# A change to a kernel

A Trainium2 kernel in Tile for eight cores. Each change is traced through the code before it is run; then its result is given, and at the end why.

## The inputs

From the reference program:

~~~python
D_MODEL = 1024
BATCH = 1
SEQ = 512
DEPTH = 1
LRU_WIDTH = D_MODEL
LRU_BLOCKS = 8
LRU_BLOCK_W = LRU_WIDTH // LRU_BLOCKS
LRU_CONV = 4
LRU_C = 8.0
HG_EXPAND = 128
HG_HEADS = D_MODEL // HG_EXPAND
HG_KDIM = HG_HEADS * HG_EXPAND
HG_VHEAD = D_MODEL // HG_HEADS
HG_VDIM = HG_HEADS * HG_VHEAD
HG_CHUNK = 32
D_FF = 2816
FFN_CONV = 3
EPS = 1e-6
IN_SPLITS = (LRU_WIDTH, LRU_WIDTH, HG_KDIM, HG_KDIM, HG_VDIM, HG_VDIM, D_MODEL, D_MODEL)
D_IN = LRU_WIDTH * 2 + HG_KDIM * 2 + HG_VDIM * 2 + D_MODEL * 2
kernel_name = "hybrid_rglru_hgrn2_convffn"
_drawn_inputs = setup_float32
def setup_float32(seed: int = 0) -> dict:
    key = jax.random.key(0)
    ks = jax.random.split(key, 24)
    f32 = jnp.float32
    def nrm(k, shape, fan_in):
        return jax.random.normal(k, shape, f32) * (fan_in ** -0.5)
    def gain(k, shape):
        return 1.0 + 0.02 * jax.random.normal(k, shape, f32)
    def bias(k, shape):
        return 0.02 * jax.random.normal(k, shape, f32)
    u = jax.random.uniform(ks[9], (DEPTH, LRU_WIDTH), f32, 0.9, 0.999)
    s = u ** (1.0 / LRU_C)
    lru_lambda = jnp.log(s) - jnp.log1p(-s)
    return {
        "x": jax.random.normal(ks[0], (BATCH, SEQ, D_MODEL), f32),
        "norm_pre_mix": gain(ks[1], (DEPTH, D_MODEL)),
        "w_in": nrm(ks[2], (DEPTH, D_MODEL, D_IN), D_MODEL),
        "conv_a_w": nrm(ks[3], (DEPTH, LRU_CONV, LRU_WIDTH), LRU_CONV),
        "conv_a_b": bias(ks[4], (DEPTH, LRU_WIDTH)),
        "lru_wa": nrm(ks[5], (DEPTH, LRU_BLOCKS, LRU_BLOCK_W, LRU_BLOCK_W), LRU_BLOCK_W),
        "lru_ba": bias(ks[6], (DEPTH, LRU_WIDTH)),
        "lru_wx": nrm(ks[7], (DEPTH, LRU_BLOCKS, LRU_BLOCK_W, LRU_BLOCK_W), LRU_BLOCK_W),
        "lru_bx": bias(ks[8], (DEPTH, LRU_WIDTH)),
        "lru_lambda": lru_lambda,
        "hg_lb_logits": 0.1 * jax.random.normal(ks[10], (DEPTH + 1, HG_KDIM), f32),
        "hg_norm_g": gain(ks[11], (DEPTH, HG_VDIM)),
        "w_branch_a": nrm(ks[12], (DEPTH, LRU_WIDTH, D_MODEL), LRU_WIDTH),
        "w_branch_b": nrm(ks[13], (DEPTH, HG_VDIM, D_MODEL), HG_VDIM),
        "w_out": nrm(ks[14], (DEPTH, D_MODEL, D_MODEL), D_MODEL),
        "norm_post_mix": gain(ks[15], (DEPTH, D_MODEL)),
        "norm_pre_ffn": gain(ks[16], (DEPTH, D_MODEL)),
        "w_up": nrm(ks[17], (DEPTH, D_MODEL, 2 * D_FF), D_MODEL),
        "conv_f_w": nrm(ks[18], (DEPTH, FFN_CONV, 2 * D_FF), FFN_CONV),
        "conv_f_b": bias(ks[19], (DEPTH, 2 * D_FF)),
        "w_down": nrm(ks[20], (DEPTH, D_FF, D_MODEL), D_FF),
        "norm_post_ffn": gain(ks[21], (DEPTH, D_MODEL)),
    }
def setup_float32(seed=0):
    import zlib
    import numpy as np
    out = dict(_drawn_inputs(seed))
    spreads = {}
    factors = {'lru_ba': 64.0,
     'lru_bx': 44.114,
     'hg_norm_g': 4.029,
     'norm_post_mix': 3.454,
     'norm_pre_ffn': 3.422,
     'conv_f_b': 3.471,
     'norm_post_ffn': 16.291}
    for name, (base, spread) in spreads.items():
        noise = np.random.default_rng([zlib.crc32(name.encode()), seed]).standard_normal(out[name].shape)
        drawn = base * np.exp(spread * noise) if base else spread * noise
        out[name] = __import__('jax').numpy.asarray(drawn.astype(out[name].dtype))
    for name, factor in factors.items():
        out[name] = (out[name] * factor).astype(out[name].dtype)
    return out
def setup_inputs():
    return {k: jnp.asarray(v).astype(jnp.bfloat16) for k, v in setup_float32(0).items()}
~~~

## The kernel

This version passes the check below.

~~~python
import math
from concourse import mybir
import concourse.bass as bass
BF = mybir.dt.bfloat16
F32 = mybir.dt.float32
A = mybir.ActivationFunctionType
ALU = mybir.AluOpType
ET = mybir.EngineType
EPS = 1e-6
G8 = [list(range(8))]
FF = 2816
FC = FF // 8
AXES = ("core_a", "core_b", "hbm")
def input_shard_spec():
    return {
        "conv_a_w": (None, None, AXES),
        "conv_a_b": (None, AXES),
        "lru_wa": (None, AXES, None, None),
        "lru_ba": (None, AXES),
        "lru_wx": (None, AXES, None, None),
        "lru_bx": (None, AXES),
        "lru_lambda": (None, AXES),
        "hg_lb_logits": (None, AXES),
        "hg_norm_g": (None, AXES),
        "w_branch_a": (None, None, AXES),
    }
def kernel(tc, ins, outs):
    nc = tc.nc
    out = outs[0]
    with tc.sbuf_pool(name="sb", bufs=1) as sb, tc.psum_pool(name="psA", bufs=3) as pA, tc.psum_pool(
        name="psB", bufs=5
    ) as pB, tc.sbuf_pool(name="rg", bufs=15) as rg, tc.sbuf_pool(name="rb", bufs=12) as rb_:
        pid = nc.sync.partition_id()
        with tc.manual_schedule(engines={ET.PE, ET.Activation, ET.DVE, ET.Pool, ET.SP}):
            _body(nc, tc, ins, out, sb, rg, rb_, pA, pB, pid)
def _body(nc, tc, ins, out, sb, rg, rb_, pA, pB, pid):
    act, dve, pool, pe, sp = nc.scalar, nc.vector, nc.gpsimd, nc.tensor, nc.sync
    def S(name, shape, dt=F32, tag=None):
        if tag is None and dt == F32 and math.prod(shape[1:]) == 512:
            return rg.tile(shape, dt, name=name, tag="ring")
        if tag is None and dt == BF and math.prod(shape[1:]) == 512 and name not in ("ones", "att_sb", "kT0", "kT1"):
            return rb_.tile(shape, dt, name=name, tag="ringb")
        if tag is None:
            return sb.tile(shape, dt, name=name)
        return sb.tile(shape, dt, name=name, tag=tag)
    def PA(name, shape, dt=F32):
        return pA.tile(shape, dt, name=name, tag="A")
    def PB(name, shape, dt=F32):
        return pB.tile(shape, dt, name=name, tag="B")
    x = ins["x"][0]
    xt = S("xt", [128, 4, 1024], BF, tag="xt")
    pr = S("pr", [11, 128], BF)
    dve.memset(pr[:], 0.0)
    prgx = S("prgx", [8, 128], BF)
    act.dma_start(out=prgx[:], in_=ins["norm_pre_mix"][0].rearrange("(k p) -> k p", p=128))
    act.dma_start(out=pr[0:4, :], in_=ins["conv_a_w"][0])
    act.dma_start(out=pr[4:5, :], in_=ins["conv_a_b"][:, :])
    act.dma_start(out=pr[5:6, :], in_=ins["lru_ba"][:, :])
    act.preload_act_table_set("natural_log_exp_and_others")
    xv = x.rearrange("(i p) c -> p i c", p=128)
    for h in range(2):
        sp.dma_start(out=xt[:, :, h * 512 : h * 512 + 512], in_=xv[:, :, h * 512 : h * 512 + 512])
    w_in = ins["w_in"][0]
    wga = S("wga", [128, 8, 8, 128], BF, tag="wgt")
    wg = {g: wga[:, g] for g in range(8)}
    chain = []
    def dep(d, on, why):
        tc.add_manual_dep(
            d.ins, on.ins.name,
            mybir.DependencyInfo(mybir.DependencyClass.Sync, mybir.DependencyReason.DATA), reason=why,
        )
    def paced(dma, depth, gate=None):
        chain.append(dma)
        if depth and len(chain) > depth:
            dep(dma, chain[-1 - depth], "pace")
        if gate is not None:
            dep(dma, gate, "gate")
        return dma
    def load_w(g, h0=0, h1=8):
        paced(sp.dma_start(
            out=wg[g][:, h0:h1],
            in_=w_in[h0 * 128 : h1 * 128, bass.ds(pid * 128 + g * 1024, 128)].rearrange("(k p) c -> p k c", p=128),
        ), 0)
    load_w(0, 0, 4)
    load_w(0, 4, 8)
    load_w(3)
    lwa = S("lwa", [128, 128], BF)
    lwx = S("lwx", [128, 128], BF)
    load_w(2)
    sp.dma_start(out=lwa[:], in_=ins["lru_wa"][0, 0])
    sp.dma_start(out=lwx[:], in_=ins["lru_wx"][0, 0])
    for g in (4, 1, 5, 6, 7):
        load_w(g)
    w_a = S("w_a", [128, 8, 128], BF)
    sp.dma_start(out=w_a[:], in_=ins["w_branch_a"][0].rearrange("(k p) c -> p k c", p=128))
    xm = S("xm", [64, 1024], BF)
    sp.dma_start(out=xm[:], in_=x[bass.ds(pid * 64, 64), :])
    prc = S("prc", [8, FC], BF)
    cfw = ins["conv_f_w"][0].rearrange("t (v c) -> t v c", v=2)
    for t in range(3):
        sp.dma_start(out=prc[t * 2 : t * 2 + 2], in_=cfw[t, :, bass.ds(pid * FC, FC)])
    cfb = ins["conv_f_b"][0].rearrange("(v c) -> v c", v=2)
    sp.dma_start(out=prc[6:8], in_=cfb[:, bass.ds(pid * FC, FC)])
    w_b = S("w_b", [128, 8, 1024], BF, tag="wb")
    w_o = S("w_o", [128, 8, 1024], BF)
    for h in range(8):
        paced(sp.dma_start(out=w_b[:, h], in_=ins["w_branch_b"][0, h * 128 : h * 128 + 128]), 5)
    w_ov = ins["w_out"][0].rearrange("(k p) c -> p k c", p=128)
    def load_wo(h0, h1, gate=None):
        for h in range(h0, h1):
            k, c = slice(h % 4 * 2, h % 4 * 2 + 2), slice(h // 4 * 512, h // 4 * 512 + 512)
            paced(sp.dma_start(out=w_o[:, k, c], in_=w_ov[:, k, c]), 5, gate)
            gate = None
    load_wo(0, 2)
    w_up = S("w_up", [128, 8, 2, FC], BF, tag="wgt")
    def load_up(v, gate=None):
        for h in range(2):
            paced(sp.dma_start(
                out=w_up[:, h * 4 : h * 4 + 4, v],
                in_=ins["w_up"][0, h * 512 : h * 512 + 512, bass.ds(pid * FC + v * FF, FC)].rearrange(
                    "(k p) c -> p k c", p=128
                ),
            ), 4, gate)
            gate = None
    w_d = [S(f"w_d{j}", [128, 8, 1024], BF, tag="wb" if j == 0 else None) for j in range(3)]
    wdv = ins["w_down"][0].rearrange("(r q) c -> q r c", q=FC)
    FT = [(0, 128), (128, 128), (256, 96)]
    def load_wd(js, gate=None, h0=0, h1=4):
        for j in js:
            o, n = FT[j]
            for h in range(h0, h1):
                paced(
                    sp.dma_start(out=w_d[j][0:n, h * 2 : h * 2 + 2], in_=wdv[o : o + n, h * 2 : h * 2 + 2, :]), 3, gate
                )
                gate = None
    ident = S("ident", [128, 128], BF)
    pool.memset(ident[:], 1.0)
    pool.affine_select(
        out=ident[:], in_=ident[:], pattern=[[1, 128]], compare_op=ALU.is_equal, fill=0.0, base=0, channel_multiplier=-1
    )
    for dst, n in (
        (pr[6:7, :], ins["lru_bx"][:, :]), (pr[7:8, :], ins["lru_lambda"][:, :]), (pr[8:10, :], ins["hg_lb_logits"][:, :]),
        (pr[10:11, :], ins["hg_norm_g"][:, :]),
    ):
        pool.dma_start(out=dst, in_=n)
    pr2 = S("pr2", [24, 128], BF)
    for i, n in enumerate(("norm_post_mix", "norm_pre_ffn", "norm_post_ffn")):
        pool.dma_start(out=pr2[i * 8 : i * 8 + 8, :], in_=ins[n][0].rearrange("(k p) -> k p", p=128))
    idf = S("idf", [128, 128])
    ones = S("ones", [128, 512], BF)
    dve.memset(ones[:], 1.0)
    cst = S("cst", [128, 4])
    dve.memset(cst[:, 0:1], EPS)
    dve.memset(cst[:, 1:2], 1e-18)
    dve.memset(cst[:, 2:3], math.log(0.5))
    eps_b, tiny_b, lnh_b = cst[:, 0:1], cst[:, 1:2], cst[:, 2:3]
    dve.tensor_copy(idf[:], ident[:])
    att_sb = S("att_sb", [128, 512], BF)
    mask = S("mask", [128, 128], BF)
    pool.memset(mask[:], 1.0)
    pool.affine_select(
        out=mask[:], in_=mask[:], pattern=[[1, 128]], compare_op=ALU.is_ge, fill=0.0, base=0, channel_multiplier=-1
    )
    pool.memset(mask[0:64, 64:128], 0.0)
    pool.memset(att_sb[:], 0.0)
    kT = S("kT0", [128, 4, 128], BF)
    vz = [S(f"vz{e}", [128, 4, 128], BF, tag=f"vz{e}") for e in range(2)]
    for e in range(2):
        pool.memset(vz[e][(1 - e) * 64 : (2 - e) * 64], 0.0)
    xaz = S("xaz", [128, 515], BF)
    pool.memset(xaz[:, 0:3], 0.0)
    yaR = [S(f"yaR{h}", [128, 8, 256], BF) for h in range(2)]
    zaR = S("zaR", [128, 8, 64], BF, tag="zaR")
    sbR = S("sbR", [128, 8, 64], BF, tag="sbR")
    ybR = S("ybR", [128, 8, 64], BF, tag="ybR")
    h2R = [S(f"h2R{h}", [128, 8, 256], BF) for h in range(2)]
    yRs = [S(f"yR{j}", [128, 8, 64], BF, tag=f"yR{j}") for j in range(3)]
    finR = S("finR", [64, 8, 1024], BF)
    warm = PA("warm", [128, 512])
    for i in range(6):
        pe.matmul(warm[:], lhsT=ones[:, 0:128], rhs=ones[:], start=True, stop=True)
    outs_ = [yaR[0][:], yaR[1][:], zaR[:], sbR[:], ybR[:], h2R[0][:], h2R[1][:], yRs[0][:], yRs[1][:], yRs[2][0:96], finR[:]]
    col = tc.collective(replica_groups=G8, shared_outs=outs_, sems=11)
    cc = col.__enter__()
    cs = cc.sems
    a2a_pat = dict(rearrange="R p S t -> S p R t")
    ag_pat = dict(repeat="R p f -> S p R f")
    def send_a2a(dst, src, sem):
        cc.remote_dma_broadcast_einops(dst, src, remote_sem=cs[sem], **a2a_pat)
        cc.wait_inc(cs[sem], 16, acquire=[dst])
    def send_ag(dst, src, sem):
        cc.remote_dma_broadcast_einops(dst, src, remote_sem=cs[sem], **ag_pat)
        cc.wait_inc(cs[sem], 16, acquire=[dst])
    ss = S("ss", [128, 2, 4])
    sr = S("sr", [128, 4])
    junk = S("junk", [128, 512], BF)
    junk2 = S("junk2", [128, 512], BF)
    rst = S("rst", [128, 4])
    xT = S("xT", [128, 8, 512], BF, tag="xT")
    xTp = [PB(f"xTp{c}", [128, 2, 512], BF) for c in range(4)]
    prm = S("prm", [128, 11])
    gx = S("prg", [128, 8])
    prgp = PA("prgp", [128, 8], BF)
    prp = PA("prp", [128, 11], BF)
    pe.transpose(prgp[:], prgx[:], ident[0:8, 0:8])
    dve.tensor_copy(gx[:], prgp[:])
    def square(h, i, eng):
        sl = xt[:, i, h * 512 : h * 512 + 512]
        if eng is act:
            act.activation(junk[:], sl, A.Square, accum_out=ss[:, h, i : i + 1])
        else:
            dve.scalar_tensor_tensor(
                out=junk2[:], in0=sl, scalar=1.0, in1=sl, op0=ALU.mult, op1=ALU.mult, accum_out=ss[:, h, i : i + 1]
            )
    sp_ = S("sp_", [128, 12])
    for h in range(2):
        for k in range(h * 4, h * 4 + 4):
            for i in range(4):
                pe.transpose(
                    xTp[k // 2][:, k % 2, i * 128 : (i + 1) * 128], xt[:, i, k * 128 : (k + 1) * 128], ident[:]
                )
        if h == 1:
            pe.transpose(prp[:], pr[:], ident[0:11, 0:11])
        for k in range(h * 4, h * 4 + 4):
            if k == 6:
                dve.tensor_copy(prm[:], prp[:])
            dve.tensor_scalar(
                out=xT[:, k], in0=xTp[k // 2][:, k % 2], scalar1=gx[:, k : k + 1], scalar2=None, op0=ALU.mult
            )
        for i in range(4):
            square(h, i, act if (h, i) != (1, 3) else dve)
    dve.tensor_tensor(out=sr[:], in0=ss[:, 0], in1=ss[:, 1], op=ALU.add)
    act.activation(sr[:], sr[:], A.Ln, scale=1.0 / 1024, bias=eps_b)
    act.activation(rst[:], sr[:], A.Exp, scale=-0.5)
    xas = S("xas", [128, 512])
    def proj(name, w, mids=(), src=None):
        p = PA(name, [128, 512])
        mids = dict(mids)
        for k in range(8):
            pe.matmul(p[:], lhsT=w[:, k], rhs=(xT if src is None else src)[:, k], start=k == 0, stop=k == 7)
            if k in mids:
                mids[k]()
        return p
    xa = proj("xa", wg[0])
    act.activation(xas[:], xa[:], A.Copy)
    act.activation(sp_[:, 0:1], prm[:, 7:8], A.Abs)
    act.activation(sp_[:, 1:2], sp_[:, 0:1], A.Exp, scale=-1.0)
    act.activation(sp_[:, 2:3], sp_[:, 1:2], A.Ln, bias=1.0)
    act.preload_act_table_set("exp_and_others")
    cd = S("cd", [128, 4, 128], BF, tag="cd")
    for j in range(4):
        pool.tensor_scalar(out=cd[:, j], in0=ident[:], scalar1=prm[:, j : j + 1], scalar2=1.0, op0=ALU.mult, op1=ALU.mult)
    dve.tensor_scalar(out=sp_[:, 3:4], in0=prm[:, 7:8], scalar1=-1.0, scalar2=0.0, op0=ALU.mult, op1=ALU.max)
    dve.tensor_tensor(out=sp_[:, 6:7], in0=prm[:, 8:9], in1=prm[:, 9:10], op=ALU.subtract)
    dve.tensor_scalar(out=sp_[:, 10:12], in0=prm[:, 5:7], scalar1=0.5, scalar2=None, op0=ALU.mult)
    hgn = S("hgn", [128, 1])
    dve.tensor_scalar(out=hgn[:], in0=prm[:, 10:11], scalar1=0.5, scalar2=None, op0=ALU.mult)
    dve.tensor_tensor(out=sp_[:, 3:4], in0=sp_[:, 3:4], in1=sp_[:, 2:3], op=ALU.add)
    dve.tensor_scalar(out=sp_[:, 4:5], in0=sp_[:, 3:4], scalar1=-4.0, scalar2=None, op0=ALU.mult)
    dve.tensor_scalar(out=sp_[:, 5:6], in0=sp_[:, 3:4], scalar1=4.0, scalar2=None, op0=ALU.mult)
    sc2, nsc2 = sp_[:, 4:5], sp_[:, 5:6]
    act.activation(sp_[:, 6:7], sp_[:, 6:7], A.Tanh, scale=0.5)
    rbp = PB("rbp", [128, 4, 128])
    def rbp_mm():
        for i in range(4):
            pe.matmul(
                rbp[:, i], lhsT=rst[:, i : i + 1].to_broadcast([128, 128]), rhs=idf[:], start=True, stop=True,
                skip_group_check=True,
            )
    fz = proj("fz", wg[3], {4: rbp_mm})
    rbx = S("rbx", [128, 512], tag="rbx")
    rbpf = rbp[:].rearrange("p a b -> p (a b)")
    dve.tensor_tensor(out=xaz[:, 3:515], in0=xas[:], in1=rbpf, op=ALU.mult)
    dve.tensor_copy(rbx[:], rbpf)
    fzz = S("fzz", [128, 512])
    dve.tensor_tensor(out=fzz[:], in0=fz[:], in1=rbx[:], op=ALU.mult)
    rbb = S("rbb", [128, 512], BF, tag="rbb")
    act.activation(rbb[:], rbx[:], A.Copy)
    thf = S("thf", [128, 512])
    dve.tensor_scalar(out=sp_[:, 7:8], in0=sp_[:, 6:7], scalar1=-0.25, scalar2=0.25, op0=ALU.mult, op1=ALU.add)
    dve.tensor_scalar(out=sp_[:, 8:9], in0=sp_[:, 7:8], scalar1=-1.0, scalar2=None, op0=ALU.mult)
    dve.tensor_scalar(out=sp_[:, 9:10], in0=sp_[:, 7:8], scalar1=-1.0, scalar2=1.0, op0=ALU.mult, op1=ALU.add)
    Bc, nBc, Ac = sp_[:, 7:8], sp_[:, 8:9], sp_[:, 9:10]
    xcp = PB("xcp", [128, 512])
    for j in range(4):
        pe.matmul(xcp[:], lhsT=cd[:, j], rhs=xaz[:, j : j + 512], start=j == 0, stop=j == 3)
    rp = PB("rp", [128, 512])
    ip = PB("ip", [128, 512])
    xcb = S("xcb", [128, 512], BF)
    xTn = S("xTn", [128, 8, 512], BF, tag="xt")
    def xn(eng, k):
        eng.tensor_tensor(out=xTn[:, k], in0=xT[:, k], in1=rbb[:], op=ALU.mult)
    xn(dve, 0)
    act.activation(xcb[:], xcp[:], A.Identity, bias=prm[:, 4:5])
    act.activation(thf[:], fzz[:], A.Tanh, scale=0.5)
    def ri_mm():
        pe.matmul(rp[:], lhsT=lwa[:], rhs=xcb[:], start=True, stop=True)
        pe.matmul(ip[:], lhsT=lwx[:], rhs=xcb[:], start=True, stop=True)
    q = proj("q", wg[2], {4: ri_mm})
    thr = S("thr", [128, 512])
    act.activation(thr[:], rp[:], A.Tanh, scale=0.5, bias=sp_[:, 10:11])
    a = S("a", [128, 512])
    act.activation(a[:], thr[:], A.Exp, scale=sc2, bias=sc2)
    thi = S("thi", [128, 512])
    act.activation(thi[:], ip[:], A.Tanh, scale=0.5, bias=sp_[:, 11:12])
    T = S("T", [128, 512])
    act.activation(T[:], thr[:], A.Tanh, scale=nsc2, bias=nsc2)
    act.preload_act_table_set("natural_log_exp_and_others")
    f = S("f", [128, 512])
    dve.tensor_scalar(out=f[:], in0=thf[:], scalar1=Bc, scalar2=Ac, op0=ALU.mult, op1=ALU.add)
    for k in range(1, 5):
        xn(dve, k)
    kk = S("kk", [128, 512])
    a2 = S("a2", [128, 512])
    xn(pool, 5)
    pool.tensor_scalar(out=kk[:], in0=thf[:], scalar1=nBc, scalar2=Bc, op0=ALU.mult, op1=ALU.add)
    xn(pool, 6)
    pool.tensor_tensor(out=a2[:], in0=a[:], in1=a[:], op=ALU.mult)
    xn(pool, 7)
    qz = S("qz", [128, 512])
    dve.tensor_tensor(out=qz[:], in0=q[:], in1=rbx[:], op=ALU.mult)
    uu = S("uu", [128, 512])
    dve.scalar_tensor_tensor(out=uu[:], in0=thi[:], scalar=1.0, in1=xcb[:], op0=ALU.add, op1=ALU.mult)
    dve.scalar_tensor_tensor(out=a2[:], in0=a2[:], scalar=1.0, in1=T[:], op0=ALU.add, op1=ALU.mult)
    lf = S("lf", [128, 512])
    th = [slice(0, 256), slice(256, 512)]
    for c in th:
        act.activation(lf[:, c], f[:, c], A.Ln)
    act.activation(a2[:], a2[:], A.Ln, bias=tiny_b)
    act.activation(a2[:], a2[:], A.Exp, scale=0.5, bias=lnh_b)
    pool.tensor_tensor(out=uu[:], in0=uu[:], in1=a2[:], op=ALU.mult)
    v = PA("v", [128, 4, 128])
    for i in range(4):
        for k in range(8):
            pe.matmul(
                v[:, i], lhsT=xT[:, k, i * 128 : (i + 1) * 128], rhs=wg[4][:, k],
                start=(i == 0 and k == 0), stop=(i == 3 and k == 7), skip_group_check=True,
            )
    vt = S("vt", [128, 4, 128], BF)
    dve.tensor_tensor(out=vt[:], in0=v[:], in1=rst[:].unsqueeze(2).to_broadcast([128, 4, 128]), op=ALU.mult)
    for e in range(2):
        pool.tensor_copy(vz[e][e * 64 : e * 64 + 64], vt[e * 64 : e * 64 + 64])
    Gc = S("Gc", [128, 8, 64])
    Gf = Gc[:].rearrange("p a b -> p (a b)")
    for c in th:
        dve.tensor_tensor_scan(
            out=Gf[:, c], data0=ones[:, c], data1=lf[:, c], initial=0.0 if c.start == 0 else Gf[:, 255:256],
            op0=ALU.mult, op1=ALU.add,
        )
    gd = S("gd", [128, 8, 64])
    for h in range(2):
        n = slice(h * 4, h * 4 + 4)
        dve.tensor_tensor(
            out=gd[:, n], in0=Gc[:, n], in1=Gc[:, n, 31:32].to_broadcast([128, 4, 64]), op=ALU.subtract
        )
    Ad = S("Ad", [128, 7])
    An = S("An", [128, 8])
    dve.memset(An[:, 7:8], 0.0)
    dve.tensor_tensor(out=Ad[:], in0=Gc[:, 1:8, 31], in1=Gc[:, 0:7, 31], op=ALU.subtract)
    Fi = S("Fi", [128, 512])
    Fq = S("Fq", [128, 512])
    gdf = gd[:].rearrange("p a b -> p (a b)")
    for c in th:
        act.activation(Fi[:, c], gdf[:, c], A.Exp, scale=-1.0)
    act.activation(Fq[:], gdf, A.Exp)
    act.activation(An[:, 0:7], Ad[:], A.Exp)
    act.preload_act_table_set("gelu_apprx_tanh_and_others")
    AnE = S("AnE", [128, 64, 8], tag="AnE")
    pool.tensor_copy(AnE[:], An[:].unsqueeze(1).to_broadcast([128, 64, 8]))
    ga = proj("ga", wg[1], src=xTn)
    og = proj("og", wg[5], src=xTn)
    ktb = S("ktb", [128, 512], BF)
    for c in th:
        dve.tensor_tensor(out=ktb[:, c], in0=kk[:, c], in1=Fi[:, c], op=ALU.mult)
    qtb = S("qtb", [128, 512], BF)
    dve.tensor_tensor(out=qtb[:], in0=qz[:], in1=Fq[:], op=ALU.mult)
    kTp = PB("kTp", [128, 4, 128], BF)
    att = PB("att", [128, 4, 128])
    dS = [PB(f"dS{h}", [128, 64, 8]) for h in range(2)]
    def kT_mm():
        for i in range(4):
            pe.transpose(kTp[:, i], ktb[:, i * 128 : (i + 1) * 128], ident[:])
        dve.tensor_copy(kT[:], kTp[:])
    def att_mm():
        for i in range(4):
            c = slice(i * 128, (i + 1) * 128)
            pe.matmul(att[:, i], lhsT=ktb[:, c], rhs=qtb[:, c], start=True, stop=True, skip_group_check=True)
    def dS_mm():
        for h in range(2):
            for n in range(8):
                i, e = n // 2, n % 2
                pe.matmul(
                    dS[h][:, :, n], lhsT=kT[:, i], rhs=vz[e][:, i, h * 64 : h * 64 + 64], start=True, stop=True,
                    skip_group_check=True,
                )
    gA = proj("gA", wg[6], {0: kT_mm, 2: att_mm, 4: dS_mm}, src=xTn)
    attv = att_sb[:].rearrange("p (a b) -> p a b", a=4)
    act.activation(attv, att[:], A.Copy)
    pool.affine_select(
        out=attv, in_=attv, pattern=[[0, 4], [1, 128]], compare_op=ALU.is_ge, fill=0.0, base=0, channel_multiplier=-1
    )
    pool.memset(attv[0:64, :, 64:128], 0.0)
    gel = S("gel", [128, 512], BF)
    act.activation(gel[:], ga[:], A.Gelu_apprx_tanh)
    tho = S("tho", [128, 512])
    act.activation(tho[:], og[:], A.Tanh, scale=0.5)
    thA = S("thA", [128, 512])
    act.activation(thA[:], gA[:], A.Tanh, scale=0.5)
    act.preload_act_table_set("natural_log_exp_and_others")
    hh = S("hh", [128, 512], BF)
    dve.tensor_tensor_scan(out=hh[:], data0=a[:], data1=uu[:], initial=0.0, op0=ALU.mult, op1=ALU.add)
    U = S("U", [128, 128, 8], BF)
    ya = [S(f"ya{h}", [128, 256], BF) for h in range(2)]
    for h in range(2):
        dve.tensor_tensor_scan(
            out=U[:, h * 64 : h * 64 + 64].rearrange("p e n -> p (e n)"),
            data0=dS[h][:].rearrange("p e n -> p (e n)"),
            data1=AnE[:].rearrange("p e n -> p (e n)"),
            initial=0.0, op0=ALU.add, op1=ALU.mult,
        )
        if h == 0:
            for j in range(2):
                c = slice(j * 256, j * 256 + 256)
                gate = dve.tensor_tensor(out=ya[j][:], in0=hh[:, c], in1=gel[:, c], op=ALU.mult)
                send_ag(yaR[j][:], ya[j][:], 0 if j == 0 else 10)
    load_wo(2, 5, gate)
    dve.scalar_tensor_tensor(out=tho[:], in0=tho[:], scalar=1.0, in1=og[:], op0=ALU.add, op1=ALU.mult)
    oT = PB("oT", [128, 512])
    sq = S("sq", [128, 512], BF)
    yn = S("yn", [128, 512])
    ssb = PB("ssb", [128, 512])
    def oT_mm():
        for i in range(4):
            pe.matmul(
                oT[:, i * 128 : (i + 1) * 128], lhsT=vt[:, i], rhs=att_sb[:, i * 128 : (i + 1) * 128],
                start=i == 0, stop=False, skip_group_check=True,
            )
        for n in range(1, 8):
            pe.matmul(
                oT[:, n * 64 : (n + 1) * 64], lhsT=U[:, :, n - 1], rhs=qtb[:, n * 64 : (n + 1) * 64],
                start=False, stop=n == 7, skip_group_check=True,
            )
        for c in th:
            act.activation(sq[:, c], oT[:, c], A.Square)
        dve.scalar_tensor_tensor(out=yn[:], in0=oT[:], scalar=hgn[:], in1=tho[:], op0=ALU.mult, op1=ALU.mult)
    def ssb_mm():
        for c in th:
            pe.matmul(
                ssb[:, c], lhsT=ones[:, 0:128], rhs=sq[:, c], start=c.start == 0, stop=c.start > 0, skip_group_check=True
            )
    gB = proj("gB", wg[7], {3: oT_mm, 6: ssb_mm}, src=xTn)
    rb = S("rb", [128, 512])
    xmp = PB("xmp", [128, 8, 64], BF)
    for k in range(8):
        pe.transpose(xmp[:, k], xm[:, k * 128 : (k + 1) * 128], ident[0:64, 0:64])
    pr2p = PB("pr2p", [128, 24], BF)
    pe.transpose(pr2p[:], pr2[:], ident[0:24, 0:24])
    prcp = PB("prcp", [128, 3, 8], BF)
    for j, (o, n) in enumerate(FT):
        pe.transpose(prcp[0:n, j], prc[:, o : o + n], ident[0:8, 0:8])
    pmc = S("pmc", [128, 3, 8])
    dve.tensor_copy(pmc[:, 0:2], prcp[:, 0:2])
    dve.tensor_copy(pmc[0:96, 2], prcp[0:96, 2])
    pm2 = S("pm2", [128, 24])
    dve.tensor_copy(pm2[:], pr2p[:])
    for c in th:
        act.activation(rb[:, c], ssb[:, c], A.Ln, scale=1.0 / 128, bias=eps_b)
    yb = S("yb", [128, 512], BF)
    for c in th:
        act.activation(rb[:, c], rb[:, c], A.Exp, scale=-0.5)
        dve.tensor_tensor(out=yb[:, c], in0=yn[:, c], in1=rb[:, c], op=ALU.mult)
    act.preload_act_table_set("exp_and_others")
    thB = S("thB", [128, 512], BF)
    act.activation(thB[:], gB[:], A.Tanh, scale=0.5)
    act.preload_act_table_set("natural_log_exp_and_others")
    send_a2a(ybR[:], yb[:].rearrange("p (s t) -> p s t", s=8), 3)
    send_a2a(sbR[:], thB[:].rearrange("p (s t) -> p s t", s=8), 1)
    zap = PA("zap", [128, 512])
    def zap_mm(h):
        for k in range(8):
            pe.matmul(
                zap[:, h * 256 : h * 256 + 256], lhsT=w_a[:, k], rhs=yaR[h][:, k], start=(h == 0 and k == 0),
                stop=(h == 1 and k == 7), skip_group_check=True,
            )
    def filler(n, name):
        p = PA(name, [128, 512])
        for i in range(n):
            pe.matmul(p[:], lhsT=ones[:, 0:128], rhs=ones[:], start=True, stop=True)
    zap_mm(0)
    zap_mm(1)
    xmT = S("xmT", [128, 8, 64], tag="xmT")
    act.activation(xmT[:], xmp[:], A.Copy)
    g1b = pm2[:, 0:8].unsqueeze(2).to_broadcast([128, 8, 64])
    g2b = pm2[:, 8:16].unsqueeze(2).to_broadcast([128, 8, 64])
    xmb = S("xmb", [128, 8, 64], BF)
    act.activation(xmb[:], xmp[:], A.Copy)
    zaG = S("zaG", [128, 512], BF)
    gate = dve.scalar_tensor_tensor(out=zaG[:], in0=thA[:], scalar=1.0, in1=zap[:], op0=ALU.add, op1=ALU.mult)
    send_a2a(zaR[:], zaG[:].rearrange("p (s t) -> p s t", s=8), 2)
    load_wo(5, 8, gate)
    load_up(0)
    load_up(1)
    load_wd([1], h1=1)
    def mm64(name, w, rhs):
        ps = [PB(name + "ab"[c], [128, 4, 64]) for c in range(2)]
        for c in range(2):
            for k in range(8):
                for m in range(4):
                    mm = c * 4 + m
                    pe.matmul(
                        ps[c][:, m], lhsT=w[:, k, mm * 128 : (mm + 1) * 128], rhs=rhs[:, k],
                        start=(k == 0 and m == 0), stop=(k == 7 and m == 3), skip_group_check=True,
                    )
        return ps
    zb = mm64("zb", w_b, ybR)
    mx2 = S("mx2", [128, 8, 64])
    mxb = S("mxb", [128, 8, 64], BF)
    hs = [slice(0, 4), slice(4, 8)]
    for c in hs:
        dve.scalar_tensor_tensor(
            out=mx2[:, c], in0=sbR[:, c], scalar=1.0, in1=zb[c.start // 4][:], op0=ALU.add, op1=ALU.mult
        )
        dve.tensor_tensor(out=mxb[:, c], in0=mx2[:, c], in1=zaR[:, c], op=ALU.add)
    o2 = mm64("o2", w_o, mxb)
    osq = S("osq", [128, 8, 64], BF)
    og1 = S("og1", [128, 8, 64], BF)
    for c in hs:
        act.activation(osq[:, c], o2[c.start // 4][:], A.Square)
        dve.tensor_tensor(out=og1[:, c], in0=o2[c.start // 4][:], in1=g1b[:, c], op=ALU.mult)
    def colsum(name, src):
        p = PB(name, [128, 64])
        for m in range(8):
            pe.matmul(p[:], lhsT=ones[:, 0:128], rhs=src[:, m], start=m == 0, stop=m == 7)
        return p
    p0 = colsum("p0", osq)
    r1 = S("r1", [128, 64])
    r1b = S("r1b", [128, 64], BF)
    act.activation(r1[:], p0[:], A.Ln, scale=0.25 / 1024, bias=eps_b)
    act.activation(r1b[:], r1[:], A.Exp, scale=-0.5, bias=lnh_b)
    act.activation(r1[:], r1[:], A.Exp, scale=-0.5, bias=lnh_b)
    xb = S("xb", [128, 8, 64], BF)
    xsq = S("xsq", [128, 8, 64], BF)
    for c in hs:
        dve.tensor_tensor(out=xb[:, c], in0=og1[:, c], in1=r1b[:].unsqueeze(1).to_broadcast([128, 4, 64]), op=ALU.mult)
    for c in hs:
        dve.tensor_tensor(out=xb[:, c], in0=xb[:, c], in1=xmb[:, c], op=ALU.add)
        if c.start == 0:
            act.activation(xsq[:, c], xb[:, c], A.Square)
        else:
            dve.tensor_tensor(out=xsq[:, c], in0=xb[:, c], in1=xb[:, c], op=ALU.mult)
    filler(4, "fill0")
    p1 = colsum("p1", xsq)
    filler(10, "fill1")
    r2 = S("r2", [128, 64])
    r2b = S("r2b", [128, 64], BF)
    act.activation(r2[:], p1[:], A.Ln, scale=1.0 / 1024, bias=eps_b)
    act.activation(r2b[:], r2[:], A.Exp, scale=-0.5)
    xg = S("xg", [128, 8, 64], BF)
    for c in hs:
        dve.tensor_tensor(out=xg[:, c], in0=xb[:, c], in1=g2b[:, c], op=ALU.mult)
    act.preload_act_table_set("gelu_apprx_tanh_and_others")
    for h in range(2):
        h2 = S(f"h2{h}", [128, 4, 64], BF)
        gate = dve.tensor_tensor(
            out=h2[:], in0=xg[:, h * 4 : h * 4 + 4], in1=r2b[:].unsqueeze(1).to_broadcast([128, 4, 64]), op=ALU.mult
        )
        send_ag(h2R[h][:], h2[:].rearrange("p k t -> p (k t)"), 4 + h)
    load_wd([0], gate)
    load_wd([1], h0=1)
    load_wd([2])
    x1 = S("x1", [128, 8, 64], tag="x1")
    pool.tensor_tensor(out=x1[:], in0=og1[:], in1=r1[:].unsqueeze(1).to_broadcast([128, 8, 64]), op=ALU.mult)
    pool.tensor_tensor(out=x1[:], in0=x1[:], in1=xmT[:], op=ALU.add)
    hv = [h2R[h][:].rearrange("p r (k t) -> p r k t", k=4) for h in range(2)]
    cv = {}
    def up_mm(p, v_, j, h):
        o, n = FT[j]
        for k in range(4):
            pe.matmul(
                p[0:n], lhsT=w_up[:, h * 4 + k, v_, o : o + n], rhs=hv[h][:, :, k, :],
                start=h == 0 and k == 0, stop=h == 1 and k == 3,
            )
    def conv3(p, v_, j):
        n = FT[j][1]
        c = S(f"c{j}{v_}", [128, 512])
        act.activation(c[0:n], p[0:n], A.Identity, scale=pmc[0:n, j, 4 + v_ : 5 + v_], bias=pmc[0:n, j, 6 + v_ : 7 + v_])
        for t in (1, 0):
            s = 2 - t
            dve.scalar_tensor_tensor(
                out=c[0:n, s:], in0=p[0:n, : 512 - s], scalar=pmc[0:n, j, t * 2 + v_ : t * 2 + v_ + 1], in1=c[0:n, s:],
                op0=ALU.mult, op1=ALU.add,
            )
        cv[v_, j] = c
    def gelu(j):
        c, n = cv[0, j], FT[j][1]
        act.activation(c[0:n], c[0:n], A.Gelu_apprx_tanh)
    for j, (o, n) in enumerate(FT):
        ps = [(PA if (j, v_) in ((0, 0), (0, 1), (1, 0)) else PB)(f"up{j}{v_}", [128, 512]) for v_ in range(2)]
        for v_, h in [(v_, h) for h in range(2) for v_ in range(2)] if j == 0 else [(v_, h) for v_ in range(2) for h in range(2)]:
            up_mm(ps[v_], v_, j, h)
        conv3(ps[0], 0, j)
        conv3(ps[1], 1, j)
        gelu(j)
        y = S(f"y{j}", [128, 8, 64], BF)
        yf = y[:].rearrange("p a b -> p (a b)")
        dve.tensor_tensor(out=yf[0:n], in0=cv[0, j][0:n], in1=cv[1, j][0:n], op=ALU.mult)
        send_a2a(yRs[j][0:n], y[0:n], 6 + j)
    act.preload_act_table_set("natural_log_exp_and_others")
    o3 = PB("o3", [128, 8, 64])
    for j, (o, n) in enumerate(FT):
        for r in range(8):
            for m in range(8):
                pe.matmul(
                    o3[:, m], lhsT=w_d[j][0:n, r, m * 128 : (m + 1) * 128], rhs=yRs[j][0:n, r],
                    start=(j == 0 and r == 0 and m == 0), stop=(j == 2 and r == 7 and m == 7), skip_group_check=True,
                )
    def rms64(name, src):
        sq_ = S(name + "sq", [128, 8, 64], BF)
        act.activation(sq_[:], src[:], A.Square)
        p = PB(name + "p", [128, 64])
        for m in range(8):
            pe.matmul(p[:], lhsT=ones[:, 0:128], rhs=sq_[:, m], start=m == 0, stop=m == 7)
        r = S(name + "r", [128, 64])
        act.activation(r[:], p[:], A.Ln, scale=1.0 / 1024, bias=eps_b)
        act.activation(r[:], r[:], A.Exp, scale=-0.5)
        return r
    r3 = rms64("r3", o3)
    og3 = S("og3", [128, 8, 64])
    dve.tensor_tensor(
        out=og3[:], in0=o3[:], in1=pm2[:, 16:24].unsqueeze(2).to_broadcast([128, 8, 64]), op=ALU.mult
    )
    dve.tensor_tensor(out=og3[:], in0=og3[:], in1=r3[:].unsqueeze(1).to_broadcast([128, 8, 64]), op=ALU.mult)
    x2 = S("x2", [128, 8, 64], BF)
    dve.tensor_tensor(out=x2[:], in0=og3[:], in1=x1[:], op=ALU.add)
    fp = PB("fp", [64, 1024], BF)
    for k in range(8):
        pe.transpose(fp[:, k * 128 : (k + 1) * 128], x2[:, k], ident[:])
    fin = S("fin", [64, 1024], BF)
    dve.tensor_copy(fin[:], fp[:])
    cc.remote_dma_broadcast_einops(finR[:], fin[:], remote_sem=cs[9], **ag_pat)
    cc.wait_inc(cs[9], 16, acquire=[finR[:]])
    col.__exit__(None, None, None)
    sp.dma_start(out=out[0].rearrange("(r p) c -> p r c", p=64), in_=finR[:])
~~~

## The check

Each version is built for the chip and then run in the instruction-level simulator with its race detector on. The run must end, and the outputs must be finite and agree with the reference within bounds. A version can fail by a data race, a semaphore race, a deadlock, NaN or inf, wrong values, a read of memory that it has not written, or a refusal by the build. The simulator fills memory that was never written with NaN and refuses most reads of bytes that still belong to an earlier tile. Tile gives a tile its slot at its first write; tiles of one tag take their slots in the order in which the code first writes them, while other ready work may be reordered; a deadlock over slots is found when the kernel is built. The race detector takes semaphore waits and drains, with what follows from them, as order. Queue order serves between TensorE's matmuls and transposes, except in the row-tile case below; on another engine it does not order a compute instruction's write after an earlier compute instruction's read, whatever the distance. It also counts as data races, when nothing orders them, two engines on one PSUM bank and 32-partition quadrant, reads included; two matmuls from different row tiles of one tiling mode into one bank and quadrant; and two Pool instructions in which different Q7 cores both read or both write the same 16 partitions, the cores being counted from each operand's start partition. A wait on an engine's compute instruction covers its earlier compute instructions. Most reads of SBUF or PSUM bytes last written under another tensor's name are refused, padding included.

## Change 1, to the kernel above

~~~diff
--- before.py
+++ after.py
@@ -1,6 +1,7 @@
 import math
 from concourse import mybir
 import concourse.bass as bass
+from concourse.libnrt import PhysicalAddress, get_dma_mask_from_physical, logical_to_physical_core_id
 BF = mybir.dt.bfloat16
 F32 = mybir.dt.float32
 A = mybir.ActivationFunctionType
@@ -175,12 +176,12 @@
     ybR = S("ybR", [128, 8, 64], BF, tag="ybR")
     h2R = [S(f"h2R{h}", [128, 8, 256], BF) for h in range(2)]
     yRs = [S(f"yR{j}", [128, 8, 64], BF, tag=f"yR{j}") for j in range(3)]
-    finR = S("finR", [64, 8, 1024], BF)
+    finR = [S(f"finR{h}", [64, 8, 512], BF) for h in range(2)]
     warm = PA("warm", [128, 512])
     for i in range(6):
         pe.matmul(warm[:], lhsT=ones[:, 0:128], rhs=ones[:], start=True, stop=True)
-    outs_ = [yaR[0][:], yaR[1][:], zaR[:], sbR[:], ybR[:], h2R[0][:], h2R[1][:], yRs[0][:], yRs[1][:], yRs[2][0:96], finR[:]]
-    col = tc.collective(replica_groups=G8, shared_outs=outs_, sems=11)
+    outs_ = [yaR[0][:], yaR[1][:], zaR[:], sbR[:], ybR[:], h2R[0][:], h2R[1][:], yRs[0][:], yRs[1][:], yRs[2][0:96], finR[0][:], finR[1][:]]
+    col = tc.collective(replica_groups=G8, shared_outs=outs_, sems=12)
     cc = col.__enter__()
     cs = cc.sems
     a2a_pat = dict(rearrange="R p S t -> S p R t")
@@ -488,8 +489,6 @@
             pe.matmul(p[:], lhsT=ones[:, 0:128], rhs=ones[:], start=True, stop=True)
     zap_mm(0)
     zap_mm(1)
-    xmT = S("xmT", [128, 8, 64], tag="xmT")
-    act.activation(xmT[:], xmp[:], A.Copy)
     g1b = pm2[:, 0:8].unsqueeze(2).to_broadcast([128, 8, 64])
     g2b = pm2[:, 8:16].unsqueeze(2).to_broadcast([128, 8, 64])
     xmb = S("xmb", [128, 8, 64], BF)
@@ -537,7 +536,6 @@
     r1b = S("r1b", [128, 64], BF)
     act.activation(r1[:], p0[:], A.Ln, scale=0.25 / 1024, bias=eps_b)
     act.activation(r1b[:], r1[:], A.Exp, scale=-0.5, bias=lnh_b)
-    act.activation(r1[:], r1[:], A.Exp, scale=-0.5, bias=lnh_b)
     xb = S("xb", [128, 8, 64], BF)
     xsq = S("xsq", [128, 8, 64], BF)
     for c in hs:
@@ -550,11 +548,24 @@
             dve.tensor_tensor(out=xsq[:, c], in0=xb[:, c], in1=xb[:, c], op=ALU.mult)
     filler(4, "fill0")
     p1 = colsum("p1", xsq)
-    filler(10, "fill1")
+    def tok_stats(name, src):
+        p = PB(name, [64, 1])
+        for m in range(8):
+            pe.matmul(p[:], lhsT=src[:, m], rhs=ones[:, 0:1], start=m == 0, stop=m == 7)
+        return p
+    p0t = tok_stats("p0t", osq)
+    ogT = PB("ogT", [64, 1024], BF)
+    for k in range(8):
+        pe.transpose(ogT[:, k * 128 : (k + 1) * 128], og1[:, k], ident[:])
+    filler(8, "fill1")
+    r1t = S("r1t", [64, 1])
+    x1 = S("x1", [64, 1024], tag="x1")
     r2 = S("r2", [128, 64])
     r2b = S("r2b", [128, 64], BF)
     act.activation(r2[:], p1[:], A.Ln, scale=1.0 / 1024, bias=eps_b)
     act.activation(r2b[:], r2[:], A.Exp, scale=-0.5)
+    act.activation(r1t[:], p0t[:], A.Ln, scale=0.25 / 1024, bias=eps_b[0:64])
+    act.activation(r1t[:], r1t[:], A.Exp, scale=-0.5, bias=lnh_b[0:64])
     xg = S("xg", [128, 8, 64], BF)
     for c in hs:
         dve.tensor_tensor(out=xg[:, c], in0=xb[:, c], in1=g2b[:, c], op=ALU.mult)
@@ -568,9 +579,11 @@
     load_wd([0], gate)
     load_wd([1], h0=1)
     load_wd([2])
-    x1 = S("x1", [128, 8, 64], tag="x1")
-    pool.tensor_tensor(out=x1[:], in0=og1[:], in1=r1[:].unsqueeze(1).to_broadcast([128, 8, 64]), op=ALU.mult)
-    pool.tensor_tensor(out=x1[:], in0=x1[:], in1=xmT[:], op=ALU.add)
+    for h in range(2):
+        c = slice(h * 512, h * 512 + 512)
+        dve.scalar_tensor_tensor(
+            out=x1[:, c], in0=ogT[:, c], scalar=r1t[:], in1=xm[:, c], op0=ALU.mult, op1=ALU.add
+        )
     hv = [h2R[h][:].rearrange("p r (k t) -> p r k t", k=4) for h in range(2)]
     cv = {}
     def up_mm(p, v_, j, h):
@@ -606,38 +619,63 @@
         dve.tensor_tensor(out=yf[0:n], in0=cv[0, j][0:n], in1=cv[1, j][0:n], op=ALU.mult)
         send_a2a(yRs[j][0:n], y[0:n], 6 + j)
     act.preload_act_table_set("natural_log_exp_and_others")
-    o3 = PB("o3", [128, 8, 64])
-    for j, (o, n) in enumerate(FT):
-        for r in range(8):
-            for m in range(8):
-                pe.matmul(
-                    o3[:, m], lhsT=w_d[j][0:n, r, m * 128 : (m + 1) * 128], rhs=yRs[j][0:n, r],
-                    start=(j == 0 and r == 0 and m == 0), stop=(j == 2 and r == 7 and m == 7), skip_group_check=True,
-                )
-    def rms64(name, src):
-        sq_ = S(name + "sq", [128, 8, 64], BF)
-        act.activation(sq_[:], src[:], A.Square)
-        p = PB(name + "p", [128, 64])
-        for m in range(8):
-            pe.matmul(p[:], lhsT=ones[:, 0:128], rhs=sq_[:, m], start=m == 0, stop=m == 7)
-        r = S(name + "r", [128, 64])
-        act.activation(r[:], p[:], A.Ln, scale=1.0 / 1024, bias=eps_b)
-        act.activation(r[:], r[:], A.Exp, scale=-0.5)
-        return r
-    r3 = rms64("r3", o3)
-    og3 = S("og3", [128, 8, 64])
-    dve.tensor_tensor(
-        out=og3[:], in0=o3[:], in1=pm2[:, 16:24].unsqueeze(2).to_broadcast([128, 8, 64]), op=ALU.mult
-    )
-    dve.tensor_tensor(out=og3[:], in0=og3[:], in1=r3[:].unsqueeze(1).to_broadcast([128, 8, 64]), op=ALU.mult)
-    x2 = S("x2", [128, 8, 64], BF)
-    dve.tensor_tensor(out=x2[:], in0=og3[:], in1=x1[:], op=ALU.add)
-    fp = PB("fp", [64, 1024], BF)
-    for k in range(8):
-        pe.transpose(fp[:, k * 128 : (k + 1) * 128], x2[:, k], ident[:])
-    fin = S("fin", [64, 1024], BF)
-    dve.tensor_copy(fin[:], fp[:])
-    cc.remote_dma_broadcast_einops(finR[:], fin[:], remote_sem=cs[9], **ag_pat)
-    cc.wait_inc(cs[9], 16, acquire=[finR[:]])
+    o3 = [PB(f"o3{h}", [128, 4, 64]) for h in range(2)]
+    def down(j, r, c):
+        n = FT[j][1]
+        for m in range(4):
+            mm = c * 4 + m
+            pe.matmul(
+                o3[c][:, m], lhsT=w_d[j][0:n, r, mm * 128 : (mm + 1) * 128], rhs=yRs[j][0:n, r],
+                start=(j == 0 and r == 0 and m == 0), stop=(j == 2 and r == 7 and m == 3), skip_group_check=True,
+            )
+    for j in range(3):
+        for r in range(8 if j < 2 else 6):
+            for c in range(2):
+                down(j, r, c)
+    for c in range(2):
+        for r in range(6, 8):
+            down(2, r, c)
+    g3b = pm2[:, 16:24].unsqueeze(2).to_broadcast([128, 8, 64])
+    sq3 = S("sq3", [128, 8, 64], BF)
+    og3 = S("og3", [128, 8, 64], BF)
+    for c in hs:
+        act.activation(sq3[:, c], o3[c.start // 4][:], A.Square)
+        dve.tensor_tensor(out=og3[:, c], in0=o3[c.start // 4][:], in1=g3b[:, c], op=ALU.mult)
+    o3T = [PB(f"o3T{h}", [64, 512], BF) for h in range(2)]
+    def o3_tr(h):
+        for k in range(4):
+            pe.transpose(o3T[h][:, k * 128 : (k + 1) * 128], og3[:, h * 4 + k], ident[:])
+    p3 = tok_stats("p3", sq3)
+    o3_tr(0)
+    o3_tr(1)
+    r3 = S("r3", [64, 1])
+    act.activation(r3[:], p3[:], A.Ln, scale=1.0 / 1024, bias=eps_b[0:64])
+    act.activation(r3[:], r3[:], A.Exp, scale=-0.5)
+    fin = [S(f"fin{h}", [64, 512], BF, tag=f"fin{h}") for h in range(2)]
+    for h in range(2):
+        c = slice(h * 512, h * 512 + 512)
+        dve.scalar_tensor_tensor(
+            out=fin[h][:], in0=o3T[h][:], scalar=r3[:], in1=x1[:, c], op0=ALU.mult, op1=ALU.add
+        )
+    for arm in tc.SwitchCoreId([ET.Pool]):
+        node = arm.node_id_4
+        rank = arm.logical % 8
+        first = arm.logical - rank
+        dst = logical_to_physical_core_id(first, node, trn_type="TRN2")
+        pa = PhysicalAddress.from_phys(dst)
+        mask = get_dma_mask_from_physical(arm.pa.phys, dst)
+        for h in range(2):
+            cc.remote_dma(
+                finR[h][:, rank], fin[h][:], remote_sem=cs[9 + 2 * h], pid=pa.pnc, routing_id=pa.rid, dma_engine_mask=mask
+            )
+        if rank == 0:
+            total = sum(
+                bin(get_dma_mask_from_physical(logical_to_physical_core_id(first + i, node, trn_type="TRN2"), dst)).count("1")
+                for i in range(8)
+            )
+            for h in range(2):
+                cc.wait_inc(cs[9 + 2 * h], total, acquire=[finR[h][:]])
     col.__exit__(None, None, None)
-    sp.dma_start(out=out[0].rearrange("(r p) c -> p r c", p=64), in_=finR[:])
+    ov = out[0].rearrange("(r p) c -> p r c", p=64)
+    for h in range(2):
+        sp.dma_start(out=ov[:, :, h * 512 : h * 512 + 512], in_=finR[h][:])
~~~

### Trace

1. The hunks in order.
   - The import adds core-address helpers.
   - `finR` becomes two tiles `[64, 8, 512]` BF; `outs_` gains an entry and `sems` goes from 11 to 12.
   - `xmT` and its ACT copy go. The second ACT write of `r1` goes.
   - `tok_stats`, `p0t` (`[64,1]`, tag B) and `ogT` (`[64,1024]` BF, tag B) are added; `fill1` shrinks from 10 to 8; `r1t` and a reshaped `x1` `[64,1024]` appear.
   - `x1` moves from Pool to two DVE instructions.
   - The tail is rebuilt: `o3` in two banks, `sq3`, `og3` BF, `o3T`, `p3`, `r3`, and `fin` in two tiles.
   - The broadcast becomes a `remote_dma` to one core under `SwitchCoreId`, with a wait only where `rank == 0`.
   - The output DMA is split in two halves on every core.

2. Semaphore indices. Sends use 0 and 10 (`yaR`), 3, 1, 2, 4 and 5 (`h2R`), and 6, 7, 8 (`yRs`). The tail uses `cs[9 + 2 * h]`, which is 9 and 11. Index 11 is new and lies inside `sems=12`; 10 is not reused. No semaphore serves two transfers.

3. SBUF. The two `finR` tiles take 8 KiB each per partition, 16 KiB as before. `x1` grows from 2 to 4 KiB while `xmT` gives back 2 KiB. `fin` is 1 + 1 KiB against 2 KiB. The growth is some small `[64,1]` tiles, so no sum is needed.

4. Ring slots. Formerly the BF ring ended `y2`, `r3sq`, `x2`; now it ends `y2`, `sq3`, `og3`. The count is unchanged. `fin{h}` has 512 elements but carries a tag, so it stays off the ring. The F32 ring loses `og3`, its last member, so no earlier slot shifts. `x1` and `xmT` were tagged and never on it.

5. PSUM tag B has five slots. First writes run `o2a, o2b, p0, p1, p0t, ogT, up11, up20, up21, o30, o31, p3, o3T0, o3T1`. Can a slot wait close a cycle? `ogT` reuses a slot whose readers are already issued. `o31` needs `ogT`'s slot if taken in rotation, and `ogT` is last read by the `x1` instructions on DVE, queued before any `conv3`. `o3T1` needs `up21`'s slot, whose reads precede `y2`, which every `down(2, ...)` needs anyway. The last five tiles are no more than the tag's five slots. `p3` is written before `o3T0`, although its tile call comes later; slots come at first write, so that is harmless. No cycle.

6. The pre-FFN residual. `p0t` is `lhsT=osq[:, m]` `[128,64]` against `ones[:, 0:1]`, eight trips accumulating `[64,1]`: per token, the sum over all 1024 channels, which is what `p0` holds broadcast. `r1t` takes the same Ln scale `0.25 / 1024`, `eps_b[0:64]`, then Exp with `lnh_b[0:64]`. Both lie before the gelu preload, so the natural-log set is still selected. `ogT` column `k*128+p` is channel `k*128+p` of `og1`, as in `xm`, whose rows start at `pid * 64`. `x1` is thus the former value transposed.

7. Legality of those operands. Transposes read BF `og1` and write BF; 1024 BF columns are 2048 bytes, one bank. The DVE instruction has one PSUM tensor, one SBUF tensor and a pointer scalar, all at partition 0; the Trainium skill's PSUM page allows at most one PSUM tensor input for VectorE. `xm` has no shared tag, so it still holds its rows. `r1` is still written by Ln and read for `r1b`; the removed second write has no remaining reader.

8. The down projection. For `c=0` and `c=1` separately, the only `start` is at `j=0, r=0, m=0`. The Trainium skill's PSUM page says this clears the bits of the whole bank for the written quadrants, so `m=1..3` first overwrite and later trips add. The two banks keep the groups apart. Trips: `j=0` and `j=1` take r 0 to 7 for both halves; `j=2` takes r 0 to 5, then r 6 and 7 per half. Every (j, r, m) occurs once, and the stop is at `(2, 7, 3)`.

9. ACT `Square` and the DVE multiply both read `o3[c]`. Would that be a same-bank collision? Each access goes through one tile, and the language orders any two engines on one bank of a tensor, so the reads are ordered. The halves lie in different tiles and may overlap safely.

10. Values at the tail. `p3` sums `sq3` per token; `r3` is its inverse root; `o3T` holds `og3` transposed in 512-column halves; `fin[h] = o3T[h]*r3 + x1[:, c]`. The channel gain comes before the transpose and the token gain after, the same product as before. BF rounding of `og3` is of the order of the final BF result.

11. The final exchange. For a group of eight, `first` is the group's core 0 and every sender writes `finR[h][:, rank]`, `[64,512]` on both sides, so slots 0 to 7 are disjoint. Core 0 waits for `total`, the sum of mask bits over senders i = 0..7, each computed by the same function the sender uses for its own mask. If each chosen engine adds one, the wait falls due only after all eight have landed. The Trainium skill's DMA page describes completion counts as one strongly ordered increment per participating engine. The two halves use different semaphores, so one cannot satisfy the other's wait.

12. What of ranks 1 to 7? No line writes their `finR`, and no wait runs there. Yet `sp.dma_start(... in_=finR[h][:])` runs on every core, so seven cores copy never-written bytes into their own `out`. No race follows, since nothing writes there. Whether it counts depends on whether those seven `out` tensors are compared, or a plain DMA copy of unwritten bytes is refused; the deciding harness lines are left out. Core 0 receives the whole `[512,1024]` result, and the explicit `rank == 0` arm makes it the only holder.

13. On core 0 the output DMA follows the acquire of `finR[h][:]`, which names those same tiles, and comes after the collective closes, so it reads landed data.

14. Weighing: steps 2 to 11 close. The riskiest access is the unwritten `finR` read on ranks 1 to 7, which would surface as an unwritten read or as NaN. For core 0's output, `cc.wait_inc(cs[9 + 2 * h], total, acquire=[finR[h][:]])` closes it. The forecast leans to a pass with the gathered output on the first core, with considerable doubt left by step 12.

Verdict before the run: it passes the check (chance of passing: 57 in 100).

### Result

The version read memory that it had not written, or went out of bounds.

~~~text
concourse.bass_interp.WorkerFailure: Worker process crashed during simulation: 2 (exit code 1), 3 (exit code 1), 4 (exit code 1), 5 (exit code 1), 6 (exit code 1), 7 (exit code 1), 8 (exit code 1)
Worker 2 raised RuntimeError: Attempt to read data for sbuf tensor finR0_205 (id: 42) accessed memory that's uninitialized
(The other workers' errors are in this exception's `raised`, and on stderr.)
~~~

## Trying a fix

Step 12 found it. Workers 2 to 8 are likely ranks 1 to 7, and `finR0_205` is `finR[0]`, read unwritten by the output DMA. Since seven `out` tensors would otherwise stay unwritten, the repair delivers both halves to every core, with a wait on each.

~~~diff
--- before.py
+++ after.py
@@ -658,22 +658,6 @@
             out=fin[h][:], in0=o3T[h][:], scalar=r3[:], in1=x1[:, c], op0=ALU.mult, op1=ALU.add
         )
-    for arm in tc.SwitchCoreId([ET.Pool]):
-        node = arm.node_id_4
-        rank = arm.logical % 8
-        first = arm.logical - rank
-        dst = logical_to_physical_core_id(first, node, trn_type="TRN2")
-        pa = PhysicalAddress.from_phys(dst)
-        mask = get_dma_mask_from_physical(arm.pa.phys, dst)
-        for h in range(2):
-            cc.remote_dma(
-                finR[h][:, rank], fin[h][:], remote_sem=cs[9 + 2 * h], pid=pa.pnc, routing_id=pa.rid, dma_engine_mask=mask
-            )
-        if rank == 0:
-            total = sum(
-                bin(get_dma_mask_from_physical(logical_to_physical_core_id(first + i, node, trn_type="TRN2"), dst)).count("1")
-                for i in range(8)
-            )
-            for h in range(2):
-                cc.wait_inc(cs[9 + 2 * h], total, acquire=[finR[h][:]])
+    for h in range(2):
+        send_ag(finR[h][:], fin[h][:], 9 + 2 * h)
     col.__exit__(None, None, None)
     ov = out[0].rearrange("(r p) c -> p r c", p=64)
~~~

Each broadcast fills all eight slots of its `finR` tile on every core and adds 16 to semaphore 9 or 11, and the acquire orders the output DMA after it. SBUF, PSUM and the semaphore total stay unchanged, as do the two halves and the token-major tail. The new risk is small, because `send_ag` already serves `yaR` and `h2R`. What remains is a fault in the rebuilt tail that the crash hid, such as wrong values or a race. Chance of passing: 88 in 100.

The patched version passed the check.

The pass confirms that `finR` is now written and acquired on every core; the patched version was not run on a chip. The patch cures the fault, but gives up the send to one core. Putting the copy under a rank test is the other place to mend; whether the check then accepts seven unwritten `out` tensors rests on lines that are not printed. "Each broadcast fills all eight slots" is false: each sender fills one slot and adds 2, and the eight together make 16.

## Why change 1 failed

The printed check fails a read of memory that the version has not written. A `wait_inc` in one arm keeps no other core from the copy. Before the change `remote_dma_broadcast_einops(finR[:], ...)` filled the buffer on every core, with the acquire there too. On a chip the seven copies would send stale SBUF to `out`. Whether that spoils the result depends on how `out` is held, which is not printed (not run).

The trace in hindsight. Step 12 found the fault and left it open: "Whether it counts depends on whether those seven `out` tensors are compared, or a plain DMA copy of unwritten bytes is refused; the deciding harness lines are left out." The rule that decides is printed. The check lists "a read of memory that it has not written" as a failure, whichever outputs are compared. The unguarded `in_=finR[h][:]` after the switch, beside a `dst` built from `first` alone, settled it before the run.

Step 14 named the read on ranks 1 to 7 as the riskiest access, then gave a closing line for core 0's output only. That acquire protects nothing on ranks 1 to 7, so the doubt of step 12 stayed open and the forecast was still a pass. Step 12 also credits the `rank == 0` arm with making core 0 the only holder; the `dst` of the sends does that.

Steps 11 and 12 also treat `wait_inc` as something that runs on a core; here it declares a count, and later users of the `acquire` buffers wait for it. The other counts hold: semaphores 9 and 11, 16 KiB of `finR`, and tag B's order, with `o31` after `ogT` and `o3T1` after `up21`. The patched version keeps all of these and passed.

To carry over. When a broadcast becomes a send to one core, check that every later read of the receive buffer runs only on cores where something has written the bytes it reads; here the copy outside the rank test read unwritten bytes on the seven others.
